# A change to a kernel

A Trainium2 kernel in raw Bass. Each change is traced through the code before it is run; then its result is given, and at the end why.

## The inputs

From the reference program:

~~~python
D_MODEL = 1024
BATCH = 1
SEQ = 512
DEPTH = 2
DEC_BATCH = 8
DEC_SEQ = 8
PAST_LEN = 512
PAGE_SIZE = 128
N_HEADS = 16
HEAD_DIM = D_MODEL // N_HEADS
N_A_LAYERS = DEPTH // 2
N_B_LAYERS = DEPTH - N_A_LAYERS
CONV_A_WIDTH = 31
FFN_CONV_WIDTH = 3
D_FF = ((8 * D_MODEL // 3 + 255) // 256) * 256
Q_BLOCK = 128
EPS = 1e-6
SB_BIAS_INIT = -7.0
kernel_name = 'yoco_conformer_stickbreak_decoder_step'
_drawn_inputs = setup_inputs
def setup_inputs(seed: int = 0) -> dict:
    key = jax.random.key(seed)
    ks = iter(jax.random.split(key, 40))
    def nrm(shape, scale):
        return jax.random.normal(next(ks), shape, jnp.float32) * scale
    def gain(shape):
        return 1.0 + nrm(shape, 0.05)
    n_pages = PAST_LEN // PAGE_SIZE
    n_used = DEC_BATCH * n_pages
    n_phys = n_used + n_used // 4
    page_table = jax.random.permutation(next(ks), n_phys)[:n_used].reshape(DEC_BATCH, n_pages).astype(jnp.int32)
    hd = N_HEADS * HEAD_DIM
    return {
        'x_prompt': nrm((BATCH, SEQ, D_MODEL), 1.0),
        'x_sample': nrm((DEC_BATCH, DEC_SEQ, D_MODEL), 1.0),
        'c_prompt': nrm((BATCH, D_MODEL), 1.0),
        'c_sample': nrm((DEC_BATCH, D_MODEL), 1.0),
        'state_conv_a': nrm((N_A_LAYERS, DEC_BATCH, CONV_A_WIDTH - 1, D_MODEL), 0.5),
        'state_ffn_conv': nrm((DEPTH, DEC_BATCH, FFN_CONV_WIDTH - 1, D_FF), 1.0),
        'cache_k': nrm((n_phys, PAGE_SIZE, N_HEADS, HEAD_DIM), 1.0),
        'cache_v': nrm((n_phys, PAGE_SIZE, N_HEADS, HEAD_DIM), 1.0),
        'page_table': page_table,
        'w_ada': nrm((DEPTH, D_MODEL, 6 * D_MODEL), D_MODEL ** -0.5),
        'b_ada': nrm((DEPTH, 6 * D_MODEL), 0.02),
        'g_pre_mix': gain((DEPTH, D_MODEL)),
        'g_post_mix': gain((DEPTH, D_MODEL)),
        'g_pre_ffn': gain((DEPTH, D_MODEL)),
        'g_post_ffn': gain((DEPTH, D_MODEL)),
        'w_a_in': nrm((N_A_LAYERS, D_MODEL, 2 * D_MODEL), D_MODEL ** -0.5),
        'w_a_dw': nrm((N_A_LAYERS, CONV_A_WIDTH, D_MODEL), CONV_A_WIDTH ** -0.5),
        'b_a_dw': nrm((N_A_LAYERS, D_MODEL), 0.02),
        'ln_a_g': gain((N_A_LAYERS, D_MODEL)),
        'ln_a_b': nrm((N_A_LAYERS, D_MODEL), 0.02),
        'w_a_out': nrm((N_A_LAYERS, D_MODEL, D_MODEL), D_MODEL ** -0.5),
        'g_kv': gain((D_MODEL,)),
        'w_kv': nrm((D_MODEL, 2 * hd), D_MODEL ** -0.5),
        'w_q': nrm((N_B_LAYERS, D_MODEL, hd), 0.5 * D_MODEL ** -0.5),
        'w_o': nrm((N_B_LAYERS, hd, D_MODEL), hd ** -0.5),
        'b_sb': SB_BIAS_INIT + nrm((N_B_LAYERS, N_HEADS), 0.1),
        'w_ffn_up': nrm((DEPTH, D_MODEL, 2 * D_FF), D_MODEL ** -0.5),
        'w_ffn_dw': nrm((DEPTH, FFN_CONV_WIDTH, D_FF), FFN_CONV_WIDTH ** -0.5),
        'b_ffn_dw': nrm((DEPTH, D_FF), 0.02),
        'w_ffn_down': nrm((DEPTH, D_FF, D_MODEL), D_FF ** -0.5),
    }
def setup_inputs(seed=0):
    import zlib
    import numpy as np
    out = dict(_drawn_inputs(seed))
    spreads = {}
    factors = {'ln_a_b': 3.499, 'b_ffn_dw': 5.696}
    for name, (base, spread) in spreads.items():
        noise = np.random.default_rng([zlib.crc32(name.encode()), seed]).standard_normal(out[name].shape)
        drawn = base * np.exp(spread * noise) if base else spread * noise
        out[name] = __import__('jax').numpy.asarray(drawn.astype(out[name].dtype))
    for name, factor in factors.items():
        out[name] = (out[name] * factor).astype(out[name].dtype)
    return out
~~~

## The kernel

This version passes the check below. Parts that the changes do not touch are left out, as marked.

~~~python
from collections import namedtuple
from contextlib import ExitStack
import numpy as np
import concourse.bass as bass
from concourse import mybir
F32 = mybir.dt.float32
F32R = mybir.dt.float32r
BF16 = mybir.dt.bfloat16
I32 = mybir.dt.int32
ALU = mybir.AluOpType
ACT = mybir.ActivationFunctionType
P = 128
D = 1024
C = D // P
TP = 512
NS, TS = 8, 8
# ... lines 17 to 19 left out
NB = 1 + NS
DEPTH = 2
FF = 2816
FC = FF // P
FH = FC // 2
HEADS, HD = 16, 64
PAIRS = HEADS // 2
WA = 31
# ... lines 28 to 33 left out
KEY_COLS = TP + (TP - 128) + 128 + (TP - 256)
# ... lines 35 to 44 left out
ADA_TILES = 4
GROUP = ADA_TILES * 4
GROUPS = DEPTH * MODS // GROUP
# ... lines 48 to 51 left out
HN = 3
# ... lines 53 to 76 left out
Block = namedtuple("Block", "phase layer unit half part k row pos")
def _blocks_in_order():
# ... lines 79 to 83 left out
    def ffn(layer, row):
        for h in range(2):
# ... lines 86 to 88 left out
            for n in range(C):
                for part in range(2):
                    out.append(Block("down", layer, n, h, part, FH, (2 * layer + part) * C + n, n))
# ... lines 92 to 114 left out
    at = {}
# ... lines 116 to 139 left out
def _banks():
# ... lines 141 to 143 left out
    for bl in BLOCKS:
# ... lines 145 to 157 left out
        else:
            if bl.part == 0:
# ... lines 160 to 180 left out
Chain = namedtuple("Chain", "r half norm ended y_stat scale square add x_stat norm_from tight")
# ... lines 182 to 202 left out
def spread_steps(b):
    made, rounded, low = [], [], []
    for ch in CHAINS:
# ... lines 206 to 210 left out
        for out, at in ((made, k), (rounded, k - 1), (low, k - 2)):
            if 0 <= at < len(steps):
                out.append(steps[at])
    return made, rounded, low
# ... lines 215 to 228 left out
def trunk_kernel(nc, x_in, c_in, par_in, b_sb_in, w_ada, w_k8, w_down, state_a, state_f,
                 cache_kt, cache_v, page_table, y_out, conv_a_p, conv_a_s, ffn_tails, k_out, v_out):
    with ExitStack() as ctx:
        cursor = [16512]
        def place(name, shape, dtype=F32, at=None):
            size = int(np.prod(shape[1:])) * (2 if dtype == BF16 else 4)
            size = (size + 31) // 32 * 32
            here = cursor[0] if at is None else at[0]
            if at is None:
                cursor[0] += size
            else:
                at[0] += size
                assert at[0] <= at[1], (name, at)
            return nc.alloc_sbuf_tensor_at(name, shape, dtype, offset=here)
# ... lines 243 to 246 left out
        def sem(name):
            return ctx.enter_context(nc.semaphore(name))
        x = place("x", [P, C, TT])
        raw_off = cursor[0]
        raw = [place(f"raw{s}", [P, FH * P]) for s in range(RING)]
        w_off = cursor[0]
        w_hi = [place(f"w_hi{s}", [P, FH * P], F32R) for s in range(RING)]
        w_lo = [place(f"w_lo{s}", [P, FH * P], F32R) for s in range(RING)]
# ... lines 255 to 267 left out
        neg_ones_r = place("neg_ones_r", [P, P], F32R)
# ... lines 269 to 282 left out
        at = wide()
# ... lines 284 to 296 left out
        ada_first += [place(f"ada_s{j}", [P, C * P], at=[o, o + C * P * 4])
                      for j, o in enumerate((w_off + 2 * FH * P * 4, w_off + 5 * FH * P * 4))]
# ... lines 299 to 309 left out
        at = temp()
# ... lines 311 to 324 left out
        mod_t = place("mod_t", [P, 4 * P], at=at)
        c_act = place("c_act", [P, C, 32], at=at)
        tap_prod.append(place(f"tap_prod{PRODS - 1}", [P, TP], at=list(at)))
        sq_ln = [place("sq_ln0", [P, TT], at=temp(shared)), place("sq_ln1", [P, TT], at=at)]
        x_first = place("x_first", [P, TT], at=temp(shared))
        g_pad = [place(f"g_pad{j}", [P, WF - 1 + HALF], at=(at if j else (at := temp(shared)))) for j in range(2)]
        g_seq = [place(f"g_seq{j}", [P, NS, WF - 1 + TS], at=at) for j in range(2)]
        x_sq_spare = place("x_sq_spare", [P, 2, HALF], at=list(at))
        cv = place("cv", [P, HALF], at=at)
        val = place("val", [P, HALF], at=at)
        ge = place("ge", [P, HALF], at=at)
        prod = place("prod", [P, HALF], at=at)
        tails = place("tails", [P, FC, (1 + NS) * 2], at=at)
        f_state = place("f_state", [P, FC, NS * 2], at=at)
        at = [att_from, temp()[1]]
        hi_at = at[0]
        sp_hi = [place(f"sp_hi{j}", [P, KEY_COLS], F32R, at=at) for j in range(2)]
        w_att = [place(f"w_att{j}", [P, KEY_COLS], at=[hi_at + j * KEY_COLS * 4, at[0]]) for j in range(2)]
        z_seq = place("z_seq", [P, TP], at=at)
        att_at = at[0]
        att = [place(f"att{j}", [P, KEY_COLS], at=at) for j in range(2)]
        sp_lo = [place(f"sp_lo{j}", [P, KEY_COLS], F32R, at=[att_at + j * KEY_COLS * 4, at[0]]) for j in range(2)]
        att_s = place("att_s", [P, PAGES * P], at=at)
        sp_new = place("sp_new", [P, PAIRS, NS * TS], at=at)
        k_page = [place(f"k_page{t}", [P, PAIRS * PAGE], at=at) for t in range(2)]
        def ring_at(offset, n):
            return [offset + n * FH * P * 4, offset + (n + 1) * FH * P * 4]
        def behind_raw(n):
            return [raw_off + n * FH * P * 4 + C * P * 4, raw_off + (n + 1) * FH * P * 4]
        at = behind_raw(0)
        ident_f = place("ident_f", [P, P], at=at)
        att_st = place("att_st", [P, PAIRS, 2, TS], at=at)
# ... lines 357 to 362 stand in the diff
                  for t, n in enumerate((s_one, s_two, RING + s_one, RING + s_two))]
        ps = ctx.enter_context(nc.psum_tensor("ps", [P, 8, 512], F32))
        def slot(s):
            return ps[:, 2 * s:2 * s + 2, 0:HALF]
        def two(ap):
            return ap.rearrange("p (b t) -> p b t", b=2)
        STAT, MEAN_BANK, TAP_BANK = 2, (0, 3), 1
        def prm(name, index, count=1):
            return par[:, PAR[name] + index:PAR[name] + index + count]
        def seq(ap):
            return ap.rearrange("p (s t) -> p s t", s=NS)
        def seq_all(tile):
            return tile[:, :, TP:TT].rearrange("p c (s t) -> p c s t", s=NS)
        def by_seq(ap):
            return ap.unsqueeze(3).to_broadcast([P, C, NS, TS])
        s_x, s_c, s_par, s_bsb, s_pages, s_state = (
            sem(n) for n in ("x_in", "c_in", "par_in", "bsb_in", "pages_in", "conv_state_in"))
        s_fstate = sem("ffn_state_in")
        ident_ready, out_summed, out_copied = sem("sum_identity_made"), sem("output_summed"), sem("output_copied")
        s_const = sem("constants")
        w_in = [sem(f"w_in{s}") for s in range(RING)]
        s_hi, s_lo, gemm_done = sem("w_hi_made"), sem("w_lo_made"), sem("block_multiplied")
        pair_free = [sem(f"bank_pair_free{s}") for s in range(2)]
        bank_free = [sem(f"bank_free{s}") for s in range(8)]
        ada_in = [sem(f"ada_in{s}") for s in range(ADA_RING)]
        ada_first_in = [sem(f"ada_first_in{n}") for n in range(PIECES)]
        first_sq, first_acc, first_seq, seq_made = (
            sem(n) for n in ("first_x_squared", "first_x_sq_added", "first_seq_step", "seq_products_made"))
        first_copied, first_turned, first_ready, first_coef = (
            sem(f"first_{n}") for n in ("rows_copied", "rows_transposed", "mod_ready", "coefficients"))
        c_ready, ada_done, mod_ready, coef_ready = (
            sem(n) for n in ("c_silu", "ada_piece_done", "mod_ready", "coefficients"))
        mod_copied, mod_turned = sem("mod_rows_copied"), sem("mod_transposed")
        diag_made, taps_pe = sem("tap_diagonals_made"), sem("pe_taps_added")
        prod_made, pool_tap, conv_summed = sem("tap_product_made"), sem("pool_tap_added"), sem("conv_sums_added")
        sq_ready, sq_used, a_stat, a_rs = (sem(n) for n in ("sq_ready", "sq_summed", "ln_sum_done", "ln_scales"))
        a_ln = sem("ln_logarithm")
        ysq_ready, y_acc = sem("y_squared"), sem("y_sq_added")
        stat_done, ln_done, rs_ready = sem("stat_done"), sem("stat_logarithm"), sem("rs_ready")
        y_seq_scaled, y_normed, x_ready = sem("y_seq_scaled"), sem("y_normed"), sem("x_ready")
        xsq_ready, x_acc = sem("x_squared"), sem("x_sq_added")
        hn_made, hn_seq, silu_made, h_hi_ready, h_ready = (
            sem(n) for n in ("hn_made", "hn_seq_step", "silu_made", "h_hi_ready", "h_ready"))
        taps, conv_seq, conv_centred, pads_ready = (
            sem(n) for n in ("taps_added", "seq_taps_added", "conv_centred", "pads_zeroed"))
        cv_tap, conv_done, gelu_done = sem("cv_tap"), sem("conv_done"), sem("gelu_done")
        edge_put, tail_saved = sem("gate_edge_put"), sem("tail_saved")
        prod_done, act_hi_done, act_ready = sem("prod_done"), sem("act_hi_done"), sem("act_ready")
        v_act, v_dve = sem("v_read_act"), sem("v_read_dve")
        conv_stored, tails_stored, kv_stored, x_stored = (
            sem(n) for n in ("conv_stored", "tails_stored", "kv_stored", "x_stored"))
        bias_row, v_doubled = sem("bias_row_summed"), sem("v_new_doubled")
        buffers_free, new_step = sem("attention_buffers_free"), sem("new_step")
        k_in, v_in = ([sem(f"{n}_page_in{s}") for s in range(PAGES)] for n in "kv")
        k_used, q_staged, new_staged = (sem(n) for n in ("k_pages_used", "q_seq_staged", "att_new_staged"))
# ... lines 418 to 423 stand in the diff
        seq_later, seq_suffixed, seq_att, seq_av, seq_o_copied, seq_o_turned = (
            sem(f"seq_{n}") for n in ("later_summed", "suffix_added", "att", "av", "o_copied", "o_turned"))
        seq_bank_free, pair_bank_free, seq_hi_done, pair_hi_done = (
            sem(n) for n in ("seq_bank_free", "pair_bank_free", "seq_o_hi", "pair_o_hi"))
        block = ctx.enter_context(nc.Block())
        def page_load(eng, i, t, buffer, cache, arrived):
            page = eng.value_load(pages[0:1, bass.ds(PAGES * i + t, 1)], min_val=0, max_val=N_PHYS - 1)
            eng.dma_start(buffer[t][:], cache[bass.ds(page, 1)].rearrange("a p c -> (a p) c")).then_inc(arrived[t], 16)
        def z_cols(j):
            return ps[:].rearrange("p b c -> p (b c)")[:, 3 * j * 512:3 * j * 512 + KEY_COLS]
        def v_bank(half, t):
            return ((6, 7, 0, 1, 2), (4, 5, 6, 7, 0))[half][t]
        def quarter(first, whole, q):
            return (first, q + 1) if q < QUARTERS - 1 else (whole, 1)
        def pair_of(ap, q):
            return ap[:, q:C:C // 2]
        def gate_number(bl):
            return (2 * bl.layer + bl.half) * FC + bl.unit // 2
        def y_number(bl):
            r = {"a_out": 0, "o": 2}.get(bl.phase, 2 * bl.layer + 1)
            return r, 2 * r + bl.half
        def wait_drained(eng, b):
            eng.wait_ge(bank_free[BANK[b]], DRAINED[b])
        @block.sync
        def _(sp):
            sp.dma_start(x[:], x_in).then_inc(s_x, 16)
            def ada_piece(n):
                if n < PIECES:
                    sp.dma_start(ada_first[n][:], w_ada[n]).then_inc(ada_first_in[n], 16)
                    return
                if n in OWN_TILE or n in OWN_AGAIN:
# ... lines 455 to 465 left out
            def weights(n):
                bl = BLOCKS[LOAD_FIRST[n]]
                src = w_down if bl.phase == "down" else w_k8
                if n >= RING:
                    sp.wait_ge(s_lo, n - RING + 1)
                sp.dma_start(raw[n % RING][:, 0:bl.k * P], src[bl.row]).then_inc(w_in[n % RING], 16)
# ... lines 472 to 515 left out
        def _(pe):
            flat = ps[:].rearrange("p b c -> p (b c)")
# ... lines 518 to 535 left out
            def one_half(b, ready=None, kbs=None):
# ... lines 537 to 540 left out
                if 0 in kbs:
                    pe.wait_ge(s_lo, LOAD[b] + 1)
                    if bl.part == 0:
                        bank_wait(b)
                for kb in kbs:
                    if ready is not None:
                        ready(kb)
                    at = bl.part * FH + kb
# ... lines 549 to 556 left out
            def stat_matmuls(src, start, stop):
                for b in range(2):
                    mm = pe.matmul(ps[:, 2 * STAT + b, 0:HALF], lhsT=mean_w[:], rhs=src[:, b * HALF:(b + 1) * HALF],
# ... lines 560 to 574 left out
            def ada_piece(n):
# ... lines 576 to 590 left out
                for j in range(2):
                    t = 2 * h + j
                    mm = pe.matmul(ps[32 * t:32 * t + 32, 7 if last else 6, :], lhsT=c_act[:, kb, :], rhs=w[:, j * 512:(j + 1) * 512],
                                   start=(kb == 0), stop=(kb == C - 1), skip_group_check=True)
                mm.then_inc(ada_done, 1)
            def turn_group(g):
                pe.wait_ge(mod_copied, g + 1)
                pe.wait_ge(mod_ready, g)
                for q in range(4):
                    mm = pe.matmul(ps[:, 6 if g >= GROUPS - 2 else 7, q * ADA_TILES * NB:(q + 1) * ADA_TILES * NB],
                                   lhsT=mod_t[:, q * P:(q + 1) * P],
                                   rhs=four_diag[:].rearrange("p a b -> p (a b)"), start=(q == 0), stop=True,
                                   skip_group_check=True)
# ... lines 604 to 612 left out
            def first_pieces(q):
                if q >= 2:
                    pe.wait_ge(*quarter(first_copied, mod_copied, q - 2))
                for kb in range(C):
# ... lines 617 to 619 left out
                    for t in range(4):
                        mm = pe.matmul(ps[32 * t:32 * t + 32, 6 + q % 2, 0:P], lhsT=c_act[:, kb, :],
                                       rhs=ada_first[n][:, (4 * k + t) * P:(4 * k + t + 1) * P],
                                       start=(kb == 0), stop=(kb == C - 1), skip_group_check=True)
# ... lines 624 to 694 left out
            def next_block(b):
# ... lines 696 to 701 left out
                elif bl.phase == "down" and bl.pos == 0:
                    ready = lambda kb: pe.wait_ge(act_ready, (2 * bl.layer + bl.half) * FC + bl.part * FH + kb + 1)
# ... lines 704 to 757 left out
                v_block(n, (2, 3, 4))
            for n in range(V_EARLY, C):
                v_block(n, range(5))
            pe.wait_ge(v_act, 3)
            pe.wait_ge(v_dve, 2)
            for b in range(K1, Q1):
                if b == Q0:
                    pe.wait_ge(v_act, 6)
                next_block(b)
            def chunk_cols(c):
                return ((0, 512), (512, 384), (1024, 256), (896, 128))[c]
            def z_pair(i):
                if i > 0:
                    pe.wait_ge(att_done, 2 * i)
                for c in range(4):
                    at, n = chunk_cols(c)
                    for j in range(2):
                        r, b0 = slice(HD * j, HD * j + HD), 3 * j * 512
                        pe.matmul(flat[:, b0 + at:b0 + at + n], lhsT=k_t[r, i, c * P:(c + 1) * P],
                                  rhs=q_t[r, i, c * P:TP],
                                  start=(c != 3), stop=True, skip_group_check=True)
                for j in range(2):
                    b0 = 3 * j * 512
                    for c in range(4):
                        at, n = chunk_cols(c)
                        mm = pe.matmul(flat[:, b0 + at:b0 + at + P], lhsT=ident[:], rhs=mask[:],
                                       start=False, stop=True, skip_group_check=True)
                    mm.then_inc(z_done, 1)
            def suffix_part(j, i, low):
                b0, part = 3 * j * 512, (sp_lo if low else sp_hi)[j]
                pe.wait_ge(sp_lo_done if low else sp_hi_done, 2 * i + (j + 1))
                for c in range(4):
# ... lines 790 to 804 stand in the diff
                pe.wait_ge(att_done, 2 * i + 2)
                for c in range(4):
                    at, n = chunk_cols(c)
                    for j in range(2):
                        mm = pe.matmul(ps[HD * j:HD * j + HD, 6, c * P:TP],
                                       lhsT=v_n[:, c, i * P + HD * j:i * P + HD * j + HD],
                                       rhs=w_att[j][:, at:at + n], start=(c == 0), stop=(c == 3), skip_group_check=True)
                mm.then_inc(av_done, 1)
            def seq_scores(i):
                pe.wait_ge(q_staged, 4 * i + 4)
                if i > 0:
                    pe.wait_ge(seq_bank_free, i)
                for t in range(PAGES):
                    pe.wait_ge(k_in[t], 16 * i + 16)
                    for a in range(2):
                        for j in range(4):
                            p = 2 * j + a
                            mm = pe.matmul(ps[32 * j:32 * j + 32, 7, t * PAGE:(t + 1) * PAGE], lhsT=q_seq[:, p, :],
                                           rhs=k_page[t][:, p * PAGE:(p + 1) * PAGE], start=(t == 0 and a == 0),
                                           stop=(a == 1), skip_group_check=True)
                mm.then_inc(k_used, 1)
            def turn_scores(i):
                pe.wait_ge(seq_z_copied, i + 1)
                for c in range(4):
                    mm = pe.matmul(ps[:, 7, c * P:(c + 1) * P], lhsT=z_seq[:, c * P:(c + 1) * P], rhs=ident_f[:],
                                   start=(c == 0), stop=True, skip_group_check=True)
                mm.then_inc(seq_turned, 1)
            def seq_suffix(i):
                pe.wait_ge(seq_sp, i + 1)
                pe.matmul(ps[:, 7, :], lhsT=tri_r[:].bitcast(F32), rhs=att_s[:], start=False, stop=True, skip_group_check=True)
                pe.wait_ge(seq_later, PAGES * (i + 1))
                mm = pe.matmul(ps[:, 7, :], lhsT=neg_ones_r[:].bitcast(F32), rhs=z_seq[:], start=False, stop=True,
                               skip_group_check=True)
                mm.then_inc(seq_suffixed, 1)
            def seq_output(i):
                pe.wait_ge(seq_att, i + 1)
                pe.wait_ge(new_staged, 4 * i + 4)
                pe.wait_ge(v_doubled, 16)
                staged = att_st[:].rearrange("p a j q -> p (a j q)")
                for c in range(PAGES + 1):
                    if c < PAGES:
                        pe.wait_ge(v_in[c], 16 * i + 16)
                    for j in range(4):
                        w = (att_s[:, c * P:(c + 1) * P] if c < PAGES else staged)[:, 32 * j:32 * j + 32]
                        v = (v_page[c] if c < PAGES else v_n[:, 4])[:, 256 * j:256 * j + 256]
                        mm = pe.matmul(ps[32 * j:32 * j + 32, 7, 0:256], lhsT=w, rhs=v, start=(c == 0),
                                       stop=(c == PAGES), skip_group_check=True)
                mm.then_inc(seq_av, 1)
            def turn_output(i):
                pe.wait_ge(seq_o_copied, i + 1)
                columns = ident_f[:].rearrange("p (j a b) -> p j a b", a=2, b=2 * TS)
                for a in range(2):
                    mm = pe.matmul(ps[:, 7, 256 + 64 * a:320 + 64 * a], lhsT=o_seq[:, a * P:(a + 1) * P],
                                   rhs=columns[:, :, a], start=(a == 0), stop=True, skip_group_check=True)
                mm.then_inc(seq_o_turned, 1)
            def new_scores():
                for b in (Q1 + C - 2, Q1 + C - 1):
                    pe.wait_ge(bank_free[BANK[b]], DRAINED[b])
                for p in range(PAIRS):
                    for j in range(2):
                        r = slice(HD * j, HD * j + HD)
                        mm = pe.matmul(ps[r, 7, p * 64:(p + 1) * 64], lhsT=k_t[r, p, TP:TT], rhs=q_t[r, p, TP:TT],
                                       start=(p == 0), stop=True, skip_group_check=True)
                mm.then_inc(new_step, 1)
                pe.wait_ge(new_step, 1)
                for j in range(2):
                    r = slice(HD * j, HD * j + HD)
                    pe.matmul(ps[r, 7, :], lhsT=one_row[0:1, 0:64],
                              rhs=bsb[0:1, j:HEADS:2].unsqueeze(2).to_broadcast([1, PAIRS, 64]),
                              start=False, stop=True, skip_group_check=True)
                for j in range(2):
                    r = slice(HD * j, HD * j + HD)
                    mm = pe.matmul(ps[r, 7, :], lhsT=ident[0:64, 0:64],
                                   rhs=mask_new[0:64, :].unsqueeze(1).to_broadcast([64, PAIRS, 64]),
                                   start=False, stop=True, skip_group_check=True)
                mm.then_inc(new_step, 1)
            def new_suffix():
                pe.wait_ge(new_step, 6)
                for j in range(2):
                    r = slice(HD * j, HD * j + HD)
                    mm = pe.matmul(ps[r, 7, :], lhsT=tri_r[r, r].bitcast(F32), rhs=sp_new[r].rearrange("p a q -> p (a q)"),
                                   start=False, stop=True, skip_group_check=True)
                mm.then_inc(new_step, 1)
            for n in range(C):
                next_block(Q1 + n)
                if n == 1:
                    pe.wait_ge(buffers_free, 1)
                    pe.wait_ge(v_act, 6)
                    pe.wait_ge(v_dve, 4)
                    for b in (Q1 - 2, Q1 - 1, Q1):
                        pe.wait_ge(bank_free[BANK[b]], DRAINED[b])
                    z_pair(0)
# ... lines 897 to 902 stand in the diff
            av_pair(0)
            pe.wait_ge(new_step, 8)
            seq_scores(0)
            turn_scores(0)
# ... lines 907 to 914 stand in the diff
            seq_scores(1)
            turn_scores(1)
            av_pair(1)
            for i in range(2, PAIRS):
                seq_suffix(i - 1)
                if i > 2:
                    av_pair(i - 1)
                seq_output(i - 1)
# ... lines 923 to 931 stand in the diff
            pe.wait_ge(pair_bank_free, PAIRS - 1)
            pe.wait_ge(att_done, 2 * PAIRS - 1)
            one_half(O0, kbs=range(C - 1))
            seq_suffix(PAIRS - 1)
            av_pair(PAIRS - 1)
            seq_output(PAIRS - 1)
            pe.wait_ge(pair_bank_free, PAIRS)
            one_half(O0, kbs=(C - 1,))
            turn_output(PAIRS - 1)
            for b in range(O0 + 1, len(BLOCKS)):
                if b == O0 + C:
                    pe.wait_ge(seq_bank_free, NS)
                if b == UP1:
                    up_pair(b)
                elif b != UP1 + 1:
                    next_block(b)
            lo, hi = half_cols(1)
            pe.wait_ge(ident_ready, 1)
            pe.wait_ge(bank_free[BANK[-3]], DRAINED[-3])
            for n in range(2 * SUM_PAIRS):
                pe.matmul(ps[:, SUM_BANKS[n], 0:HALF], lhsT=ident_sum[:], rhs=x[:, n, lo:hi], start=True, stop=False)
            for p in range(SUM_PAIRS):
                pe.wait_ge(y_normed, (N_CHAINS - 1) * (C // 2) + p + 1)
                for n in (2 * p, 2 * p + 1):
                    mm = pe.matmul(ps[:, SUM_BANKS[n], 0:HALF], lhsT=ident_sum[:], rhs=y[:, n, lo:hi], start=False, stop=True)
                mm.then_inc(out_summed, 1)
        @block.scalar
        def _(act):
            act.dma_start(c_raw[:], c_in).then_inc(s_c, 16)
            act.dma_start(par[:], par_in).then_inc(s_par, 16)
            act.wait_ge(s_c, 16)
# ... lines 963 to 1043 left out
            def seq_products(i, taps_of):
# ... lines 1045 to 1048 left out
                for k in taps_of:
                    out, src, w = s_prod[:, :, :, k], u_s[:, i, :, k:k + TS], prm("w_a_dw", i * WA + k)
                    if k == 0:
                        ins = act.activation(out, src, ACT.Identity, bias=prm("b_a_dw", i), scale=w)
                    else:
                        ins = act.activation(out, src, ACT.Copy, scale=w)
                if taps_of.stop == WA:
                    ins.then_inc(seq_made, 1)
            def tap_products(i, part):
                if part.start == 0:
                    act.wait_ge(pair_free[1], i + 1)
                for n in part:
# ... lines 1061 to 1214 left out
            def after_block(b):
                bl = BLOCKS[b]
                if bl.phase in ("a_out", "o") or (bl.phase == "down" and bl.part == 1):
# ... lines 1218 to 1261 left out
            def weights(j, i):
                act.wait_ge(suffixed, 2 * i + (j + 1))
# ... lines 1264 to 1340 left out
        def _(dve):
# ... lines 1342 to 1352 left out
            def scale_coef(j, l, at, gain):
                dve.scalar_tensor_tensor(out=a_mod[j][:], in0=mod[:, l, at:at + C, :], scalar=1.0, in1=gain_of(gain, l),
                                         op0=ALU.add, op1=ALU.mult).then_inc(coef_ready, 1)
# ... lines 1356 to 1358 left out
            def bias_mod(g):
# ... lines 1360 to 1363 left out
                src = ps[:, 6 if g >= GROUPS - 2 else 7, 0:GROUP * NB].rearrange("p (q t b) -> p t q b", q=4, b=NB)
                dve.wait_ge(mod_turned, g + 1)
                dve.tensor_tensor(out, src, b, ALU.add).then_inc(mod_ready, 1)
            COEF = {0: (0, 1), 2: (1, 3), 4: (0, 5), 5: (1, 7)}
            def norm_make(norm, n, h):
# ... lines 1369 to 1372 left out
                if n is None:
# ... lines 1374 to 1381 left out
                    dve.tensor_tensor(t, t, by_seq(mod[:, layer, at:at + C, 1:NB]), ALU.add).then_inc(hn_made, 1)
# ... lines 1383 to 1394 left out
            def norm_low(norm, n, h):
# ... lines 1396 to 1402 left out
                out, high, src = h_lo[:, n, lo:hi], h_hi[:, n, lo:hi].bitcast(F32), hn[o % HN][:, 0:hi - lo]
                if norm in (1, 3):
                    dve.tensor_tensor(out, src, high, ALU.subtract).then_inc(h_ready, 1)
                else:
                    layer, at = SHIFT[norm]
                    dve.scalar_tensor_tensor(out=out, in0=src, scalar=mod[:, layer, at + n, 0:1], in1=high,
                                             op0=ALU.add, op1=ALU.subtract).then_inc(h_ready, 1)
            dve.wait_ge(s_x, 16)
            for n in range(1, C):
# ... lines 1412 to 1414 left out
                dve.tensor_tensor(x_first[:], x_first[:], sq[:, n % 2, :], ALU.add).then_inc(first_acc, 1)
# ... lines 1416 to 1418 left out
            def first_mod(q):
                b = pair_of(par[:, PAR["b_ada"]:PAR["b_ada"] + C], q), pair_of(par[:, PAR["b_ada"] + C:PAR["b_ada"] + 2 * C], q)
                src = ps[:, 2 * STAT + q % 2, 0:ADA_TILES * NB].rearrange("p (t b) -> p t b", b=NB)
                shift, scale = (pair_of(mod[:, 0, j * C:(j + 1) * C], q) for j in range(2))
                dve.wait_ge(*quarter(first_turned, mod_turned, q))
                dve.tensor_tensor(shift, src[:, 0:2], b[0].unsqueeze(2).to_broadcast([P, 2, NB]), ALU.add)
                dve.tensor_tensor(scale, src[:, 2:4], b[1].unsqueeze(2).to_broadcast([P, 2, NB]), ALU.add)\
                    .then_inc(quarter(first_ready, mod_ready, q)[0], 1)
                dve.wait_ge(*quarter(first_ready, mod_ready, q))
                dve.scalar_tensor_tensor(out=pair_of(a_mod[0], q), in0=scale, scalar=1.0,
                                         in1=pair_of(gain_of("g_pre_mix", 0), q), op0=ALU.add, op1=ALU.mult)\
# ... lines 1430 to 1437 left out
            def first_seq_make(q):
# ... lines 1439 to 1444 left out
                dve.tensor_tensor(t, t, each(pair_of(mod[:, 0, 0:C], q)[:, :, 1:NB]), ALU.add).then_inc(hn_made, 1)
            def first_low(n):
                dve.wait_ge(h_hi_ready, STEP[0, n, None] + 1)
                dve.scalar_tensor_tensor(out=h_lo[:, n, 0:TP], in0=h_first[:, n // (C // 2), :], scalar=mod[:, 0, n, 0:1],
                                         in1=h_hi[:, n, 0:TP].bitcast(F32), op0=ALU.add, op1=ALU.subtract)\
# ... lines 1450 to 1468 left out
            def tap(i, n):
# ... lines 1470 to 1472 left out
                if n >= DVE_TAPS[i]:
                    dve.wait_ge(taps, g + n)
                    if i < C - 1:
                        dve.tensor_tensor(tap_sum[:], ps[:, 5, :], tap_sum[:], ALU.add).then_inc(taps, 1)
                    elif n == DVE_TAPS[i]:
                        dve.wait_ge(pool_tap, POOL_DONE[i + 1])
                        dve.tensor_tensor(y[:, i, 0:TP], ps[:, 4, :], y[:, i, 0:TP], ALU.add).then_inc(taps, 1)
                    else:
                        dve.tensor_tensor(y[:, i, 0:TP], ps[:, 5, :], y[:, i, 0:TP], ALU.add).then_inc(taps, 1)
# ... lines 1482 to 1488 left out
                if n == 0:
                    ins = dve.tensor_scalar(out, u_p[:, i, k:k + TP], prm("w_a_dw", i * WA + k), prm("b_a_dw", i),
                                            ALU.mult, ALU.add)
                elif n == turn and not PE_TAPS[i]:
                    ins = dve.tensor_scalar(out, u_p[:, i, k:k + TP], prm("w_a_dw", i * WA + k), None, ALU.mult)
                else:
                    if n == turn:
                        dve.wait_ge(taps_pe, PE_SUMS[i])
                    to = out
                    if i < C - 1 and n >= DVE_TAPS[i] - 2 and not odd:
                        to = tap_sum[:]
                        if i:
                            dve.wait_ge(conv_summed, i)
                    ins = dve.scalar_tensor_tensor(out=to, in0=u_p[:, i, k:k + TP], scalar=prm("w_a_dw", i * WA + k),
                                                   in1=ps[:, TAP_BANK, :] if n == turn else out,
                                                   op0=ALU.mult, op1=ALU.add)
                ins.then_inc(taps, 1)
            def early_taps(i, part):
                if part.start == 0:
                    dve.wait_ge(pair_free[1], i + 1)
                for n in part:
                    tap(i, n)
            def late_taps(i, part):
                for n in part:
                    tap(i, n)
            def seq_conv(i):
                dve.wait_ge(seq_made, i + 1)
                dve.tensor_reduce(out=seq(y[:, i, TP:TT]), in_=s_prod[:], axis=mybir.AxisListType.X, op=ALU.add)\
# ... lines 1517 to 1575 left out
            def drain_y(b):
                bl = BLOCKS[b]
                m, n = y_number(bl)[1], bl.pos
                if n:
# ... lines 1580 to 1582 left out
                    dve.tensor_tensor(y_sum[bl.half][:], y_sum[bl.half][:], y_sq[n % 2][:], ALU.add).then_inc(y_acc, 1)
            def scale_pair(c, p):
# ... lines 1585 to 1598 left out
                dve.tensor_tensor(x[:, 2 * p:2 * p + 2, lo:hi], x[:, 2 * p:2 * p + 2, lo:hi], t, ALU.add)\
                    .then_inc(x_ready, 1)
            def add_pair(c, p):
# ... lines 1602 to 1606 left out
                if p < C // 2:
                    spare = CHAINS[c].tight and p == 2
                    dve.tensor_tensor(x_sum[:], x_sum[:], (x_sq_spare if spare else x_sq)[:], ALU.add).then_inc(x_acc, 1)
                else:
                    dve.tensor_tensor(x_sum[:, 0, :], x_sum[:, 0, :], x_sum[:, 1, :], ALU.add).then_inc(x_acc, 1)
            def chain_steps(b):
                for c, ch in enumerate(CHAINS):
# ... lines 1614 to 1619 left out
                    for p in range(1, C // 2 + 1):
                        if at == ch.add[p - 1]:
# ... lines 1622 to 1629 left out
                made, _, low = spread_steps(b)
                for norm, n, h in low:
# ... lines 1632 to 1635 left out
            def gate_conv(b):
# ... lines 1637 to 1642 left out
                for j in (1, 0):
# ... lines 1644 to 1649 left out
                    for out, src in parts:
                        ins = dve.scalar_tensor_tensor(out=out, in0=src, scalar=w, in1=out, op0=ALU.mult, op1=ALU.add)
# ... lines 1652 to 1667 left out
            def after_block(b):
                bl = BLOCKS[b]
                if bl.phase in ("a_out", "o") or (bl.phase == "down" and bl.part == 1):
# ... lines 1671 to 1708 left out
            def softplus(j, i):
                dve.wait_ge(lned, 2 * i + (j + 1))
                dve.scalar_tensor_tensor(out=att[j][:], in0=z_cols(j), scalar=bsb[:, 2 * i + j:2 * i + j + 1],
                                         in1=att[j][:], op0=ALU.add, op1=ALU.max).then_inc(sp_done, 1)
            def softplus_lo(j, i):
                dve.wait_ge(sp_hi_done, 2 * i + (j + 1))
                dve.tensor_tensor(sp_lo[j][:], att[j][:], sp_hi[j][:].bitcast(F32), ALU.subtract).then_inc(sp_lo_done, 1)
# ... lines 1716 to 1718 left out
            def seq_o(i):
                dve.wait_ge(seq_o_turned, i + 1)
                for lo in range(2):
                    if lo:
                        dve.wait_ge(seq_hi_done, i + 1)
                    for j in range(2):
                        r = slice(HD * j, HD * j + HD)
                        src = ps[r, 7, 256:384].rearrange("p (a t h q) -> p t a h q", a=2, h=2, q=TS)[:, :, :, j]
                        hi, low = (h[r, :, TP + i * TS:TP + (i + 1) * TS].rearrange("p (t a) q -> p t a q", a=2)
                                   for h in (h_hi, h_lo))
                        if lo:
                            ins = dve.tensor_tensor(low, src, hi.bitcast(F32), ALU.subtract)
                        else:
                            ins = dve.tensor_copy(hi, src)
# ... lines 1733 to 1742 left out
            def seq_max(i):
                dve.wait_ge(new_staged, 4 * i + 2)
# ... lines 1745 to 1748 left out
                for c in range(PAGES - 1, 0, -1):
                    dve.wait_ge(seq_later, PAGES * (i + 1) - c)
                    dve.tensor_tensor(z_seq[:, (c - 1) * P:c * P], z_seq[:, c * P:(c + 1) * P], att_s[:, c * P:(c + 1) * P], ALU.add)\
                        .then_inc(seq_later, 1)
            dve.wait_ge(s_const, CONSTS)
            dve.tensor_reduce(out=bsb_row[:], in_=bsb_sel[:], axis=mybir.AxisListType.X, op=ALU.add).then_inc(bias_row, 1)
# ... lines 1755 to 1801 left out
        def _(pool):
# ... lines 1803 to 1825 left out
            pool.tensor_copy(neg_ones_r[:], neg_ones_f[:]).then_inc(s_const, 1)
# ... lines 1827 to 1851 left out
            for i in range(C):
                out = y[:, i, 0:TP]
                for n in range(1, POOL_TAPS[i]):
# ... lines 1855 to 1862 left out
                    pool.tensor_tensor(out, tap_prod[(g - 1) % PRODS][:] if n == 1 else out, tap_prod[g % PRODS][:], ALU.add)\
                        .then_inc(pool_tap, 1)
                    if i and n == LATE_SUM:
                        pool.wait_ge(taps, TAP_DONE[i - 1])
                        pool.tensor_tensor(y[:, i - 1, 0:TP], y[:, i - 1, 0:TP], tap_sum[:], ALU.add).then_inc(conv_summed, 1)
# ... lines 1868 to 1891 left out
                    wait_drained(pool, b)
                    pool.tensor_copy(tails[:, i, 0:2], g_pad[j][:, HP:HP + 2])
                    pool.tensor_copy(tails[:, i, 2:].rearrange("p (s t) -> p s t", t=2), g_seq[j][:, :, TS:TS + 2])\
                        .then_inc(tail_saved, 1)
                pool.wait_ge(tail_saved, g0)
                pool.wait_ge(s_fstate, 16 * (layer + 1))
                put_edge(0)
                for i in range(FC):
                    if i + 1 < FC:
                        put_edge(i + 1)
                    save_tail(i)
                if layer == DEPTH - 1:
                    pool.wait_ge(gemm_done, FINAL["up", layer, 1] + 1)
                    pool.tensor_copy(ident_sum[:], ident[:]).then_inc(ident_ready, 1)
                pool.wait_ge(tail_saved, g0 + FC)
                pool.dma_start(ffn_tails[layer], tails[:]).then_inc(tails_stored, 16)
            pool.wait_ge(mod_ready, GROUPS)
            pool.dma_start(f_state[:], state_f[0]).then_inc(s_fstate, 16)
            first_half(0)
            second_half(0)
            pool.wait_ge(v_act, 6)
            pool.wait_ge(v_dve, 4)
            pool.dma_start(v_n[64:P, 4, :], v_n[0:64, 4, :]).then_inc(v_doubled, 16)
            pool.dma_start(v_out[0:TP].rearrange("(t p) c -> p t c", p=P), v_n[:, 0:4, :]).then_inc(kv_stored, 16)
            pool.dma_start(v_out[TP:TT], v_n[0:TT - TP, 4, :]).then_inc(kv_stored, 16)
            for b in (Q0 - 2, Q0 - 1):
                wait_drained(pool, b)
            pool.dma_start(k_out, k_t[:]).then_inc(kv_stored, 16)
            pool.wait_ge(tails_stored, 16)
            pool.wait_ge(h_ready, STEP[4, C - 1, 1] + 1)
            pool.tensor_copy(ident_f[:], ident[:]).then_inc(buffers_free, 1)
            pool.memset(att_st[:], 0.0).then_inc(buffers_free, 1)
# ... lines 1924 to 1929 stand in the diff
                for j in range(2):
                    r = slice(HD * j, HD * j + HD)
                    for a in range(2):
                        at = 2 * TS * a + TS * j
                        pool.tensor_copy(q_seq[r, a:PAIRS:2, at:at + TS], q_t[r, a:PAIRS:2, TP + i * TS:TP + (i + 1) * TS])\
                            .then_inc(q_staged, 1)
            def stage_new(dst, src, i):
                for j in range(2):
                    r = slice(HD * j, HD * j + HD)
                    pool.tensor_copy(dst[r, :, j, :], src[r, :, i * TS:(i + 1) * TS]).then_inc(new_staged, 1)
            pool.wait_ge(s_pages, 16)
            stage_q(0)
            pool.wait_ge(s_lo, O_LOAD + 1)
            pool.wait_ge(gemm_done, O0)
            for t in range(PAGES):
                page_load(pool, 0, t, v_page, cache_v, v_in)
            pool.wait_ge(new_step, 6)
            stage_new(sp_st, sp_new, 0)
            pool.wait_ge(new_step, 8)
            stage_new(att_st, att_new, 0)
# ... lines 1950 to 1957 stand in the diff
                stage_new(att_st, att_new, i)
            pool.wait_ge(av_done, PAIRS)
            pool.wait_ge(seq_o_turned, NS)
            pool.dma_start(f_state[:], state_f[1]).then_inc(s_fstate, 16)
            first_half(1)
            second_half(1)
            pool.wait_ge(conv_stored, 32)
            pool.wait_ge(kv_stored, 48)
            pool.wait_ge(tails_stored, 32)
_OUTS = [("y_t", (P, C, TT)), ("conv_a_p", (P, C, WA - 1)), ("conv_a_s", (P, C, NS, WA - 1 + TS)),
         ("ffn_tails", (DEPTH, P, FC, 2 * NB)), ("k_t", (P, PAIRS, TT)), ("v", (TT, D))]
def _blocks(w, k, cols):
    return w.reshape(k, P, -1, cols).transpose(2, 1, 0, 3).reshape(-1, P, k * cols)
def _features(a):
    a = a.reshape(*a.shape[:-1], -1, P)
    return np.moveaxis(a, -1, 0)
def kernel(**inputs):
    import concourse.bacc as bacc
    from concourse.bass_utils import run_bass_kernel_spmd
    v = {name: np.asarray(a) for name, a in inputs.items()}
    tokens = np.concatenate([v["x_prompt"].reshape(TP, D), v["x_sample"].reshape(NS * TS, D)])
    c_rows = np.concatenate([v["c_prompt"], v["c_sample"]])
    par = np.concatenate(
        [_features(v[n]).reshape(P, -1) for n in ("g_pre_mix", "g_post_mix", "g_pre_ffn", "g_post_ffn", "b_a_dw",
                                                  "ln_a_g", "ln_a_b")]
        + [_features(v["g_kv"]).reshape(P, -1),
           _features(v["w_a_dw"][0]).transpose(0, 2, 1).reshape(P, -1),
           _features(v["b_ffn_dw"]).reshape(P, -1),
           _features(v["w_ffn_dw"]).transpose(0, 1, 3, 2).reshape(P, -1),
           _features(v["b_ada"]).reshape(P, -1)], axis=1)
    def alternate(a, b):
        return np.stack([_blocks(a, C, P), _blocks(b, C, P)], axis=1).reshape(-1, P, C * P)
    def up(layer, hf):
        w, n = v["w_ffn_up"][layer], FH * P
# ... lines 1992 to 1998 left out
    w_down = np.concatenate([_blocks(v["w_ffn_down"][layer][hf * FH * P:(hf + 1) * FH * P], FH, P)
# ... lines 2000 to 2035 left out
~~~

## The check

Each version is built for the chip and then run in the instruction-level simulator with its race detector on. The run must end, and the outputs must be finite and agree with the reference within bounds. A version can fail by a data race, a semaphore race, a deadlock, NaN or inf, wrong values, a read of memory that it has not written, or a refusal by the build. The simulator fills memory that was never written with NaN and refuses most reads of bytes that still belong to an earlier tile.

## Change 1, to the kernel above

~~~diff
--- before.py
+++ after.py
@@ -357,6 +357,8 @@
         sp_st = place("sp_st", [P, PAIRS, 2, TS], at=at)
         o_seq = place("o_seq", [P, 2 * P], at=behind_raw(1))
         q_seq = place("q_seq", [P, PAIRS, 4 * TS], at=behind_raw(2))
+        lo_sum = [place(f"lo_sum{j}", [P, 3 * P], F32R, at=[w_off + j * FH * P * 4 + C * P * 4, w_off + (j + 1) * FH * P * 4])
+                  for j in range(2)]
         s_one, s_two = ((SLOT[O_LOAD] + n) % RING for n in (1, 2))
         k_page += [place(f"k_page{2 + t}", [P, PAIRS * PAGE], at=ring_at(raw_off, (O_LOAD + 2 * t) % RING)) for t in range(2)]
         v_page = [place(f"v_page{t}", [P, D], at=ring_at(w_off, n))
@@ -418,6 +420,7 @@
         z_done, exped, capped, lned, sp_done, suffixed, att_done, av_done = (
             sem(n) for n in ("z_done", "exp_done", "exp_capped", "ln_done", "softplus_done", "suffix_added",
                              "att_done", "av_done"))
+        lo_pair, lo_summed = sem("low_parts_of_two_chunks"), sem("low_parts_summed")
         sp_hi_done, sp_lo_done = sem("softplus_hi"), sem("softplus_lo")
         seq_z_copied, seq_turned, seq_exped, seq_capped, seq_lned, seq_sp = (
             sem(f"seq_{n}") for n in ("z_copied", "z_turned", "exp", "exp_capped", "ln", "softplus"))
@@ -790,15 +793,27 @@
                     at, n = chunk_cols(c)
                     pe.matmul(flat[:, b0 + at:b0 + at + n], lhsT=tri_r[:], rhs=part[:, at:at + n],
                               start=False, stop=True, skip_group_check=True)
+                if low:
+                    return
                 for c in range(3):
                     at = chunk_cols(c)[0]
                     for c2 in range(c + 1, 4):
                         at2, n2 = chunk_cols(c2)
-                        mm = pe.matmul(flat[:, b0 + at + (c2 - c) * P:b0 + at + (c2 - c) * P + n2],
-                                       lhsT=neg_ones_r[:], rhs=part[:, at2:at2 + n2],
-                                       start=False, stop=True, skip_group_check=True)
-                if low:
-                    mm.then_inc(suffixed, 1)
+                        pe.matmul(flat[:, b0 + at + (c2 - c) * P:b0 + at + (c2 - c) * P + n2],
+                                  lhsT=neg_ones_r[:], rhs=part[:, at2:at2 + n2],
+                                  start=False, stop=True, skip_group_check=True)
+            def suffix_sums(j, i):
+                b0, low, added = 3 * j * 512, sp_lo[j], lo_sum[j]
+                at = [chunk_cols(c)[0] for c in range(4)]
+                for to, src in ((at[0] + P, low[:, at[1]:at[1] + P]), (at[1] + P, low[:, at[2]:at[2] + P]),
+                                (at[2] + P, low[:, at[3]:at[3] + P])):
+                    pe.matmul(flat[:, b0 + to:b0 + to + P], lhsT=neg_ones_r[:], rhs=src, start=False, stop=True,
+                              skip_group_check=True)
+                pe.wait_ge(lo_summed, 2 * i + j + 1)
+                pe.matmul(flat[:, b0 + at[1] + 2 * P:b0 + at[1] + 3 * P], lhsT=neg_ones_r[:], rhs=added[:, 2 * P:3 * P],
+                          start=False, stop=True, skip_group_check=True)
+                pe.matmul(flat[:, b0 + at[0] + 2 * P:b0 + at[0] + 4 * P], lhsT=neg_ones_r[:], rhs=added[:, 0:2 * P],
+                          start=False, stop=True, skip_group_check=True).then_inc(suffixed, 1)
             def av_pair(i):
                 if i > 0:
                     pe.wait_ge(pair_bank_free, i)
@@ -897,6 +912,7 @@
                 elif n in (4, 5):
                     suffix_part(n - 4, 0, False)
                     suffix_part(n - 4, 0, True)
+                    suffix_sums(n - 4, 0)
             new_scores()
             z_pair(1)
             new_suffix()
@@ -907,8 +923,10 @@
             suffix_part(0, 1, False)
             suffix_part(0, 1, True)
             suffix_part(1, 1, False)
+            suffix_sums(0, 1)
             seq_suffix(0)
             suffix_part(1, 1, True)
+            suffix_sums(1, 1)
             seq_output(0)
             z_pair(2)
             turn_output(0)
@@ -923,9 +941,11 @@
                 suffix_part(0, i, False)
                 turn_output(i - 1)
                 suffix_part(0, i, True)
+                suffix_sums(0, i)
                 suffix_part(1, i, False)
+                suffix_part(1, i, True)
                 seq_scores(i)
-                suffix_part(1, i, True)
+                suffix_sums(1, i)
                 turn_scores(i)
                 if i + 1 < PAIRS:
                     z_pair(i + 1)
@@ -1924,6 +1944,23 @@
             pool.memset(sp_st[:], 0.0).then_inc(buffers_free, 1)
             pool.memset(q_seq[:], 0.0).then_inc(buffers_free, 1)
             pool.wait_ge(buffers_free, 4)
+            def low_sums(j, i):
+                low, added = sp_lo[j], lo_sum[j]
+                one, two_, three = 512, 1024, 896
+                pool.wait_ge(sp_lo_done, 2 * i + j + 1)
+                if i:
+                    pool.wait_ge(suffixed, 2 * i + j - 1)
+                    pool.wait_ge(q_staged, 4 * i + 4)
+                    pool.wait_ge(new_staged, 4 * i + 2 if i > 1 else 4)
+                pool.tensor_tensor(added[:, 2 * P:3 * P], low[:, two_ + P:two_ + 2 * P].bitcast(F32),
+                                   low[:, three:three + P].bitcast(F32), ALU.add).then_inc(lo_pair, 1)
+                pool.tensor_tensor(added[:, 0:P], low[:, one + P:one + 2 * P].bitcast(F32),
+                                   low[:, two_:two_ + P].bitcast(F32), ALU.add)
+                pool.wait_ge(lo_pair, 2 * i + j + 1)
+                pool.tensor_tensor(added[:, P:2 * P], low[:, one + 2 * P:one + 3 * P].bitcast(F32),
+                                   added[:, 2 * P:3 * P].bitcast(F32), ALU.add).then_inc(lo_summed, 1)
+            low_sums(0, 0)
+            low_sums(1, 0)
             for b in (O0 - 2, O0 - 1):
                 wait_drained(pool, b)
             def stage_q(i):
@@ -1950,8 +1987,16 @@
             for i in range(1, NS):
                 pool.wait_ge(k_used, i)
                 stage_q(i)
+                if i == 1:
+                    low_sums(0, i)
+                    low_sums(1, i)
+                    pool.wait_ge(lo_summed, 2 * i + 2)
                 pool.wait_ge(seq_suffixed, i)
                 stage_new(sp_st, sp_new, i)
+                if i > 1:
+                    low_sums(0, i)
+                    low_sums(1, i)
+                    pool.wait_ge(lo_summed, 2 * i + 2)
                 pool.wait_ge(seq_av, i)
                 for t in range(PAGES):
                     page_load(pool, i, t, v_page, cache_v, v_in)
~~~

### Trace

1. The diff, in order.
 - `lo_sum[0..1]`: [P, 3*P] F32R, behind the first C*P columns of `w_hi[0]` and `w_hi[1]`.
 - Semaphores `lo_pair`, `lo_summed`.
 - `suffix_part`: the low pass returns after the triangle matmuls and no longer increments `suffixed`; new `suffix_sums` does the low cross terms and increments it.
 - Four PE call sites, with `suffix_part(1, i, True)` moved ahead of `seq_scores(i)` for i >= 2.
 - Pool: `low_sums`, called for i=0 after `buffers_free` reaches 4, for i=1 before the `seq_suffixed` wait, for i>1 after `stage_new(sp_st, sp_new, i)`.

2. Space. FH = 11, C = 8. The range is (11-8)*128*4 = 1536 bytes and the tile is 3*128*4 = 1536 bytes, so the assert holds exactly. `v_page` is [P, 1024], 4096 bytes = C*P*4, so a page at a slot's start stops where `lo_sum` starts. `k_page[2..3]` lie in the raw ring. `cursor[0]` does not grow.

3. Does a weight block use those columns while `lo_sum` lives? Only "down" blocks are printed with k = FH. Layer 0's precede the Q blocks on PE, and z_pair(0) is issued after them. The skill's TensorE page says matmuls complete in program order, so `z_done`, and through it `sp_lo_done`, places the Pool write after the old reads. Layer 1's down blocks follow O0, after the last `suffixed`. Loads take `0:bl.k * P`. The split into `w_hi` is in left-out lines, so its column range cannot be confirmed.

4. Arithmetic. Chunk starts are 0, 512, 1024, 896. The old loop put into chunk 0: block 1 gets c1[q1]; block 2 gets c1[q2]+c2[q2]; block 3 gets c1[q3]+c2[q3]+c3[q3]. Into chunk 1: c2[q2], then c2[q3]+c3[q3]. Into chunk 2: c3[q3].
 New direct terms: 128 from 512:640; 640 from 1024:1152; 1152 from 896:1024. These are c1[q1], c2[q2], c3[q3].
 Pool: added[256:384] = low[1152:1280]+low[896:1024] = c2[q3]+c3[q3]; added[0:128] = low[640:768]+low[1024:1152] = c1[q2]+c2[q2]; added[128:256] = low[768:896] + added[256:384].
 Targets: 512+256 = 768 for the first, 256:512 for the other two. All six blocks match. No output crosses a bank: 256:512 ends at bank 0's edge, 768:896 is in bank 1, and j=1 shifts by three banks. `start=False` keeps accumulating. The sums are rounded once more to F32R, small against an already small low part.

5. Operands. Pool reads and writes SBUF only. Reads are bitcast to F32 and the output is F32R, as `h_lo` has on Vector and `neg_ones_r` on Pool. PE then reads F32R written under the name `lo_sum`.

6. Is Pool's read of its own sum ordered? The first add increments `lo_pair`, and the third follows `wait_ge(lo_pair, 2 * i + j + 1)`: 1, 2, 3, up to 16. The middle add has no increment, while PE reads its bytes after `lo_summed`. That increment comes from the later third add, over the same partitions and so the same cores. The GPSIMD page says each core takes its next instruction after finishing its share, so the third's completion over all cores covers the middle one.

7. Reuse of `lo_sum[j]`: pair i waits `suffixed >= 2i+j-1`. PE's read for pair i-1 increments to 2(i-1)+j+1 = 2i+j-1. For (0,1) this is 1, for (1,7) it is 14. Exact.

8. Reuse of `sp_lo[j]`, which shares bytes with `att[j]`. Pool is a new reader. A new `att` needs z of pair i+1, `z_pair(i+1)` waits `att_done 2i+2`, and `weights(j, i)` waits `suffixed 2i+j+1`. That increment now follows `wait_ge(lo_summed, 2 * i + j + 1)`, so Pool has finished. `w_att[j]` over `sp_hi[j]` is covered too: the high matmuls precede the increment on PE.

9. Deadlock at i=0. Pool waits `sp_lo_done` 1 and 2 before `stage_q(0)`. PE reaches z_pair(0) at n=1 needing `buffers_free` 1, already given. At n=4 and 5 it needs `lo_summed` 1 and 2. `q_staged` is needed only later, by `seq_scores(0)`. The old next Pool waits were drains of O0-2 and O0-1, which lie behind n=5 on PE anyway.

10. i=1. Pool passes `k_used` 1 and stages q (`q_staged` 8). `new_staged` is 4 from i=0, as waited. It then waits `sp_lo_done` 3 and 4, `suffixed` 1 and 2. PE: suffix (0,1), high of (1,1), `suffix_sums(0,1)` needs `lo_summed` 3, seq_suffix(0), low of (1,1), sums needing 4. seq_suffix(0) needs no Pool work behind `low_sums`. `seq_output(0)` needs `new_staged` 4 and the v pages, both earlier on Pool.

11. i=2. PE: seq_suffix(1) gives `seq_suffixed` 2; Pool stages sp_st, making `new_staged` 4+4+2 = 10, equal to 4*2+2; `q_staged` is 12. Then `lo_summed` 5 and 6. PE's `seq_output(1)` needs `new_staged` 8 and v pages of i=1, done in Pool's trip 1. For i=7: 4*7+2 = 30 and q 32, met the same way; `lo_summed` 16 comes before `one_half(O0)` and pair 7's output.

12. Can the move ahead of `seq_scores(i)` close a cycle? PE now needs `sp_lo_done 2i+2` before the page scores. It would lock if Vector copied those scores to `z_seq` before `softplus_lo(1, i)`. Printed `softplus_lo` waits only `sp_hi_done`, and the high part was already needed before the scores. The issuer and place of the `seq_z_copied` step are left out. The turned scores came after the low pass before too, so steps after `seq_turned` add nothing. No cycle is visible.

13. Semaphore uses: `suffixed`, `lo_pair` and `lo_summed` each have one incrementing engine, in pair order, with monotone thresholds.

14. Weighing. Shapes, sums, buffer reuse and counts close. The riskiest new access is Pool's read of `sp_lo[j]` against the next `att[j]` write, closed by `pe.wait_ge(lo_summed, 2 * i + j + 1)` ahead of the `suffixed` increment. What remains is the unseen Vector order of step 12 and the unseen width of the split. The forecast is a pass, with a deadlock as the main alternative.

Verdict before the run: it passes the check (chance of passing: 77 in 100).

### Result

The version passed the check. It also gave the right result on a Trainium2 chip.

## Why change 1 passed

A near version failed with a data race:

~~~text
RaceCondition: Serialization hazard (Pool instruction with Q7 core 0 reading SBUF partitions 64-79 then Pool instruction with Q7 core 4 reading SBUF partitions 64-79): the earlier instruction is Pool instruction #258 and engine Pool is only synchronized with Pool instructions through #246 when the current instruction issues; two Q7 cores both reading, or both writing, the same 16 SBUF partitions at the same time can corrupt data and hang the Pool engine (seen on trn2 hardware). Make the Pool engine wait for the earlier instruction's completion before it issues the current one.
Earlier instruction:
[cut]
~~~

From that version to this one:

~~~diff
--- before.py
+++ after.py
@@ -1951,4 +1951,6 @@
                 if i:
                     pool.wait_ge(suffixed, 2 * i + j - 1)
+                    pool.wait_ge(q_staged, 4 * i + 4)
+                    pool.wait_ge(new_staged, 4 * i + 2 if i > 1 else 4)
                 pool.tensor_tensor(added[:, 2 * P:3 * P], low[:, two_ + P:two_ + 2 * P].bitcast(F32),
                                    low[:, three:three + P].bitcast(F32), ALU.add).then_inc(lo_pair, 1)
@@ -1989,4 +1991,5 @@
                     low_sums(0, i)
                     low_sums(1, i)
+                    pool.wait_ge(lo_summed, 2 * i + 2)
                 pool.wait_ge(seq_suffixed, i)
                 stage_new(sp_st, sp_new, i)
@@ -1994,4 +1997,5 @@
                     low_sums(0, i)
                     low_sums(1, i)
+                    pool.wait_ge(lo_summed, 2 * i + 2)
                 pool.wait_ge(seq_av, i)
                 for t in range(PAGES):
~~~

The place that breaks most easily is on Pool. `low_sums` works on all 128 partitions, while `stage_q` and `stage_new` copy in halves, `r = slice(HD * j, HD * j + HD)`. Counted from each operand's start, partitions 64-79 belong to core 0 in a copy starting at 64 and to core 4 in a full-height add.

The near version's message names that pair: core 0 reading, then core 4 reading, with nothing making Pool wait for the earlier instruction. It names the earlier instruction only as #258, its text being cut; core 0 on partitions 64-79 means an operand that starts at 64, so it is likely a staging copy. The rule that two reads alone are a hazard comes from the message; the GPSIMD page warns only about reading what another core wrote.

Half-height copies before the adds are covered by `pool.wait_ge(q_staged, 4 * i + 4)` and `pool.wait_ge(new_staged, 4 * i + 2 if i > 1 else 4)`. At i=1 these are 8 and 4, at i=2 they are 12 and 10: every copy issued so far. Adds before later copies are covered by `pool.wait_ge(lo_summed, 2 * i + 2)`.

At i=0, `buffers_free` 4 covers the memsets. Before `stage_q(0)`, `wait_drained` likely gives the order: PE passes `lo_summed` 2 in `suffix_sums(1, 0)` before the last Q block. The block numbering is left out.

The trace in hindsight. The forecast was right, but no step examined what the near version shows to be the real risk. Steps 10 and 11 recount the thresholds 8, 4, 12 and 10 correctly, yet treat them only as progress counts. Step 6 uses the core map only among full-height adds, where it agrees. Step 14 ranks the reuse of `sp_lo[j]` as riskiest; that access is closed, but the near run failed elsewhere. One count is false, without effect on the verdict: step 1 speaks of four PE call sites, while the diff adds five calls of `suffix_sums`, one for pair 0, two for pair 1 and two in the loop. 

Steps 3, 9 and 12 rested on left-out lines. The pass shows no fault from the split's width in step 3 and no deadlock from the moved low pass in step 12.

To carry over. When full-height Pool instructions are added among Pool copies that start at partition 64, check for a completion wait in both directions, even where both only read.
